# A change to a kernel

A Trainium2 kernel in raw Bass. Each change is traced through the code before it is run; then its result is given, and at the end why.

## The inputs

From the reference program:

~~~python
D_MODEL = 1024
BATCH = 1
SEQ = 512
DEPTH = 2
N_MEM = 256
N_HEADS = 4
HEAD_DIM = 64
BRANCH_W = N_HEADS * HEAD_DIM
N_BRANCH = 5
ROPE_THETA = 500000.0
ROT_64 = 16
ROT_32 = 8
Q_BLOCK = 128
IDX_HEADS = 8
IDX_DIM = 32
TOPK_MAX = 256
MOBA_BLOCK = 256
MOBA_TOPK = 3
MOBA_Q_CHUNK = 64
DIFF_DIM = 32
Q_LORA = 256
KV_LORA = 128
MLA_NOPE = 64
MLA_ROPE = 32
MLA_V = 64
DN_ALPHA = (2 * DEPTH) ** 0.25
DN_BETA = (8 * DEPTH) ** -0.25
LN_EPS = 1e-5
RMS_EPS = 1e-6
IN_LAYOUT = (
    ("a_q", BRANCH_W), ("a_k", BRANCH_W), ("a_v", BRANCH_W),
    ("i_q", IDX_HEADS * IDX_DIM), ("i_k", IDX_DIM), ("i_w", IDX_HEADS),
    ("b_q", BRANCH_W), ("b_k", BRANCH_W), ("b_v", BRANCH_W),
    ("c_q", BRANCH_W), ("c_k", BRANCH_W), ("c_v", BRANCH_W),
    ("d_cq", Q_LORA), ("d_ckv", KV_LORA), ("d_kr", MLA_ROPE),
    ("e_q", BRANCH_W),
    ("z", N_BRANCH * BRANCH_W),
    ("g", N_BRANCH * D_MODEL),
)
IN_WIDTH = sum(s for _, s in IN_LAYOUT)
def setup_inputs(seed: int = 0) -> dict:
    key = jax.random.key(seed)
    ks = jax.random.split(key, 16)
    f32 = jnp.float32
    def nrm(k, shape, scale):
        return jax.random.normal(k, shape, f32) * scale
    return {
        "x": nrm(ks[0], (BATCH, SEQ, D_MODEL), 1.0),
        "mem": nrm(ks[1], (BATCH, N_MEM, D_MODEL), 1.0),
        "ln0_g": 1.0 + nrm(ks[2], (D_MODEL,), 0.02),
        "ln0_b": nrm(ks[3], (D_MODEL,), 0.02),
        "w_in": nrm(ks[4], (DEPTH, D_MODEL, IN_WIDTH), D_MODEL ** -0.5),
        "mla_q_norm": 1.0 + nrm(ks[5], (DEPTH, Q_LORA), 0.02),
        "w_uq": nrm(ks[6], (DEPTH, Q_LORA, N_HEADS * (MLA_NOPE + MLA_ROPE)), Q_LORA ** -0.5),
        "mla_kv_norm": 1.0 + nrm(ks[7], (DEPTH, KV_LORA), 0.02),
        "w_ukv": nrm(ks[8], (DEPTH, KV_LORA, N_HEADS * (MLA_NOPE + MLA_V)), KV_LORA ** -0.5),
        "diff_lam": nrm(ks[9], (DEPTH, 4, DIFF_DIM), 0.1),
        "diff_norm": 1.0 + nrm(ks[10], (DEPTH, 2 * DIFF_DIM), 0.02),
        "w_mem_kv": nrm(ks[11], (DEPTH, D_MODEL, 2 * BRANCH_W), D_MODEL ** -0.5),
        "w_branch": nrm(ks[12], (DEPTH, N_BRANCH, BRANCH_W, D_MODEL), BRANCH_W ** -0.5 * DN_BETA),
        "w_out": nrm(ks[13], (DEPTH, D_MODEL, D_MODEL), D_MODEL ** -0.5 * DN_BETA),
        "ln_g": 1.0 + nrm(ks[14], (DEPTH, D_MODEL), 0.02),
        "ln_b": nrm(ks[15], (DEPTH, D_MODEL), 0.02),
    }
def setup_inputs(seed=0):
    import zlib
    import numpy as np
    out = dict(_drawn_inputs(seed))
    spreads = {}
    factors = {'mem': 7.104,
     'ln0_g': 2.775,
     'ln0_b': 2.668,
     'mla_q_norm': 8.0,
     'w_uq': 5.112,
     'mla_kv_norm': 8.0,
     'w_ukv': 3.924,
     'diff_lam': 8.0,
     'diff_norm': 8.0,
     'w_mem_kv': 6.735}
    for name, (base, spread) in spreads.items():
        noise = np.random.default_rng([zlib.crc32(name.encode()), seed]).standard_normal(out[name].shape)
        drawn = base * np.exp(spread * noise) if base else spread * noise
        out[name] = __import__('jax').numpy.asarray(drawn.astype(out[name].dtype))
    for name, factor in factors.items():
        out[name] = (out[name] * factor).astype(out[name].dtype)
    return out
~~~

## The kernel

This version passes the check below. Parts that the changes do not touch are left out, as marked.

~~~python
from contextlib import ExitStack
import numpy as np
import concourse.bass as bass
from concourse import mybir
F32 = mybir.dt.float32
F32R = mybir.dt.float32r
ALU = mybir.AluOpType
ACT = mybir.ActivationFunctionType
AX = mybir.AxisListType
P = 128
D = 1024
T = 512
DEPTH = 2
NT = T // P
KD = D // P
MEM = 256
NH = 4
HD = 64
BW = NH * HD
N_BRANCH = 5
IH, ID = 8, 32
TOPK = min(256, T // 4)
ROUNDS = TOPK // 8
QL, KVL = 256, 128
MR = 32
ROPE_THETA = 500000.0
ALPHA = (2 * DEPTH) ** 0.25
LN_EPS = 1e-5
RMS_EPS = 1e-6
MASKED = -1.0e30
TAKEN = -3.0e38
NAMES = [("a_q", BW), ("a_k", BW), ("a_v", BW), ("i_q", IH * ID), ("i_k", ID), ("i_w", IH),
         ("b_q", BW), ("b_k", BW), ("b_v", BW), ("c_q", BW), ("c_k", BW), ("c_v", BW),
         ("d_cq", QL), ("d_ckv", KVL), ("d_kr", MR), ("e_q", BW), ("z", N_BRANCH * BW), ("g", N_BRANCH * D)]
OFF = {}
_at = 0
for _n, _w in NAMES:
    OFF[_n] = _at
    _at += _w
IN_WIDTH = _at
BRANCH = {b: i for i, b in enumerate("ABCDE")}
SCALE = {"A": HD ** -0.5, "B": HD ** -0.5, "C": (HD // 2) ** -0.5, "D": (HD + MR) ** -0.5, "E": HD ** -0.5}
UNITS = NT * NH
CHUNKS = {
    "E": [(OFF["e_q"], BW), (OFF["z"] + 4 * BW, BW)],
    "IX": [(OFF["i_q"], IH * ID + ID + IH)],
    "A1": [(OFF["a_v"], BW), (OFF["z"], BW)], "A0": [(OFF["a_q"], 2 * BW)],
    "B1": [(OFF["b_v"], BW), (OFF["z"] + BW, BW)], "B0": [(OFF["b_q"], 2 * BW)],
    "C1": [(OFF["c_v"], BW), (OFF["z"] + 2 * BW, BW)], "C0": [(OFF["c_q"], 2 * BW)],
    "D0": [(OFF["d_cq"], QL + KVL + MR)], "D1": [(OFF["z"] + 3 * BW, BW)],
}
for _b in "ABCDE":
    for _c in range(2):
        CHUNKS[f"g{_b}{_c}"] = [(OFF["g"] + BRANCH[_b] * D + _c * 512, 512)]
WIDTH = {c: sum(w for _, w in r) for c, r in CHUNKS.items()}
WIDTH["O0"] = WIDTH["O1"] = 512
WIDTH["DU"] = 640
ORDER = ["IX", "E", "A1", "A0", "B1", "B0", "gE0", "gE1", "gB0", "gB1", "C0", "C1", "gA0", "gA1",
         "D0", "D1", "DU", "gC0", "gC1", "gD0", "gD1", "O0", "O1"]
LAG_T, LAG_V = 2, 3
WIDE = "AD"
def prep_steps(b, j):
    if b == "D":
        return [("qt", b, j), ("ev", b, j)]
    return ([("qt", b, j // 2)] if j % 2 == 0 else []) + [("ev", b, j)]
def att_steps(b):
    if b in WIDE:
        return wide_steps(b)
    out = [] if b == "E" else [[("qt", b, 0)]] + [[x, ("er",) + x[1:]] for j in range(2) for x in prep_steps(b, j) if x[0] == "ev"] + [[]]
    if b == "D":
        out = [[("qt", b, 0)], [("ev", b, 0)], [("er", b, 0), ("qt", b, 1)], [("ev", b, 1)], [("er", b, 1)], []]
    for i in range(UNITS + LAG_V):
        out.append([("V", b, i - LAG_V)] if i >= LAG_V else [])
        if i >= LAG_V and (i - LAG_V) % NT == NT - 1:
            out[-1].append(("fo", b, (i - LAG_V) // NT))
        if 0 <= i - LAG_T < UNITS:
            out[-1].append(("T", b, i - LAG_T))
        out.append([("S", b, i)] if i < UNITS else [])
        if b != "E" and i in (4, 8):
            out[-1] += prep_steps(b, 1 + i // 4)
        if b != "E" and i in (5, 9):
            out[-2].append(("er", b, 1 + i // 4))
        if i >= LAG_V and (i - LAG_V) % NT == NT - 1:
            out[-1].append(("fin", b, (i - LAG_V) // NT))
    return out
def wide_steps(b):
    if b == "D":
        out = [[("qt", b, 0)], [("ev", b, 0)], [("er", b, 0), ("qt", b, 1)], [("ev", b, 1)], [("er", b, 1)], [("vs", b, 0), ("vr", b, 0)]]
    else:
        out = [[("qt", b, 0)], [("ev", b, 0), ("er", b, 0)], [("ev", b, 1), ("er", b, 1)], [("vs", b, 0), ("vr", b, 0)]]
    for i in range(UNITS + LAG_V + 1):
        first, second = [], []
        u = i - LAG_V
        j = u // NT
        if 0 <= u < UNITS and u % 2 == 1:
            first.append(("V", b, u))
        if 0 <= i - LAG_T < UNITS:
            first.append(("T", b, i - LAG_T))
            second.append(("pr", b, i - LAG_T))
        if u >= NT and u % NT == 0:
            first.append(("fa", b, j - 1))
            if j < NH:
                second.append(("vr", b, j))
        if i < UNITS:
            second.append(("S", b, i))
        if i in (4, 8):
            second += prep_steps(b, 1 + i // 4)
        if i in (5, 9):
            first.append(("er", b, 1 + i // 4))
        if 0 <= u < UNITS and u % NT == NT - 2:
            second.append(("fin", b, j))
        if 0 <= u < UNITS and u % NT == NT - 1:
            second += [("fo", b, j)] + ([("vs", b, j + 1)] if j + 1 < NH else [])
        if i == 12:
            second.append(("zj", b, 0))
        if u == UNITS:
            second.append(("zj", b, 1))
        out += [first, second]
    return out
def diff_operands():
    parts = [("C", j, m, part) for j in range(2) for m in range(2) for part in range(2)]
    return [[("qt", "C", 0)], [("ev",) + parts[0]]] + [[("er",) + a, ("ev",) + b] for a, b in zip(parts, parts[1:])] + [[("er",) + parts[-1]]]
def diff_steps():
    out, early = [], {}
    for j in range(2, NH):
        for n in range(4):
            at = 2 * (4 * j - 4) + 1 + n
            early.setdefault(at, []).append(("ev", "C", j) + divmod(n, 2))
            early.setdefault(at + 1, []).insert(0, ("er", "C", j) + divmod(n, 2))
    for i in range(UNITS + 3):
        first, second = [], []
        if 0 <= i - 3 < UNITS:
            first.append(("V", "C", i - 3))
            if (i - 3) % NT == NT - 1:
                first.append(("fo", "C", (i - 3) // NT))
        if i >= 7 and i % NT == 3 or i == UNITS + 2:
            second.append(("fin", "C", (i - 4) // NT if i % NT == 3 else NH - 1))
        if 0 <= i - 2 < UNITS:
            first.append(("T", "C", i - 2))
        if i < UNITS:
            first.append(("S", "C", 2 * i))
            second.insert(0, ("S", "C", 2 * i + 1))
        if 0 <= i - 1 < UNITS:
            first.append(("W", i - 1))
        if i == 3:
            second.append(("qt", "C", 1))
        out += [first + early.get(2 * i, []), second + early.get(2 * i + 1, [])]
    return out
PLACES = [
    ("zero halves", ("B1", 3, 0), ("B1", 3, 0), 0.0),
    ("index transposes", ("E", 0, 3), ("E", 2, 1), 0.0),
    ("E queries", ("A1", 0, 0), ("A1", 2, 0), 0.0),
    ("E attention", ("A1", 2, 0), ("B1", 1, 2), 0.0),
    ("index scores", ("E", 2, 2), ("A0", 2, 1), 0.0),
    ("top of tile 1", ("A0", 0, 2), ("B1", 0, 3), 0.0),
    ("top of tile 2", ("B1", 1, 0), ("B0", 3, 0), 0.0),
    ("E out", ("B1", 2, 0), ("B1", 2, 2), 0.0),
    ("A rotations", ("B0", 0, 0), ("B0", 2, 3), 0.0),
    ("B attention", ("gE0", 1, 0), ("gE1", 3, 3), 0.0),
    ("top of tile 3", ("gE0", 2, 0), ("gE1", 3, 4), 0.0),
    ("B out", ("gE1", 3, 4), ("gB0", 0, 1), 0.0),
    ("norm gains", ("gB0", 1, 0), ("gB0", 1, 0), 0.0),
    ("A attention", ("gB0", 0, 2), ("C0", 1, 2), 0.0),
    ("A out", ("C0", 1, 3), ("C0", 2, 2), 0.0),
    ("lambda", ("gB0", 2, 0), ("gB0", 2, 0), 0.0),
    ("C operands", ("C1", 0, 3), ("C1", 2, 3), 0.0),
    ("C attention", ("C1", 3, 0), ("D0", 3, 1), 0.0),
    ("D norms", ("D0", 3, 1), ("D1", 0, 2), 0.0),
    ("roots and C norms", ("D1", 1, 0), ("D1", 2, 3), 0.0),
    ("D latents", ("D1", 1, 1), ("D1", 3, 1), 0.0),
    ("C out", ("gC0", 0, 0), ("gC0", 0, 2), 0.0),
    ("D attention", ("gC0", 0, 3), ("gC1", 3, 3), 0.0),
    ("D out", ("gC1", 3, 4), ("gD0", 0, 1), 0.0),
]
def units(c):
    return 1 if c == "DU" else 4
WEIGHTS = [(c, u) for c in ORDER for u in range(units(c))]
def parts(c):
    return 5 if c[0] == "g" else 4
def width(group):
    c = group[0]
    return 512 if c[0] == "g" else WIDTH[c]
def size(c):
    return 10 * P if c[0] == "g" else 2 * WIDTH[c]
def plan():
    groups = []
    for c in ORDER:
        order = [(u, t) for u in range(units(c)) for t in range(parts(c))]
        if c == "IX":
            order = [(0, 0), (1, 0), (0, 1), (1, 1), (2, 0), (2, 1), (0, 2), (1, 2), (2, 2), (0, 3), (1, 3), (2, 3)] + [(3, t) for t in range(NT)]
        elif c == "O1":
            order = [(0, t) for t in range(NT)] + [(1, 0), (1, 1), (2, 0), (3, 0), (2, 1), (3, 1)] + [(u, t) for t in (2, 3) for u in range(1, 4)]
        groups += [(c, u, t) for u, t in order]
    at = {g: i for i, g in enumerate(groups)}
    extra = [[] for _ in groups]
    split_at = {}
    def spread(steps, first, last, bend=0.0):
        a, b = at[first], at[last]
        total, place, passed = sum(width(g) for g in groups[a:b + 1]), a, 0
        for i, s in enumerate(steps):
            x = i / len(steps)
            while passed + width(groups[place]) <= total * ((1 - bend) * x + bend * x * x) + 1e-6:
                passed += width(groups[place])
                place += 1
            extra[place].extend(s)
    for old, new in zip(WEIGHTS, WEIGHTS[3:]):
        split_at[at[old + (parts(old[0]) - 1,)]] = [("split",) + new]
    splits = [("split",) + w for w in WEIGHTS[:3]]
    start = [("ln0", 0, part) for part in ("sums", "scale", "gain")]
    start += [("ln0", 1, "sums"), splits[0], ("ln0", 1, "scale"), ("ln0", 1, "gain"), ("mkv", 0), ("xj", 0, 0), ("xj", 0, 1), ("ez",),
              splits[1], ("ln0", 2, "sums"), ("ln0", 2, "scale"), ("ln0", 3, "sums"), ("ln0", 2, "gain"), ("mkv", 1), ("mv",),
              ("xj", 1, 0), ("xj", 1, 1), ("ln0", 3, "scale"), splits[2]]
    extra[at[(ORDER[0], 1, 1)]] += [("xj", 2, 0), ("xj", 2, 1), ("ln0", 3, "gain")]
    extra[at[(ORDER[0], 2, 2)]] += [("xj", 3, 0), ("xj", 3, 1)]
    extra[at[(ORDER[0], 0, 3)]].append(("ek",))
    def tiles(*kind):
        return [[kind + (t,)] for t in range(NT)]
    idx = [[("I", t, h)] for t in range(1, NT) for h in range(IH)]
    tops = [[[(kind, t, r)] for r in range(ROUNDS) for kind in ("top", "take")] for t in range(NT)]
    steps_of = {
        "index transposes": tiles("ixj"), "index scores": idx, "top of tile 1": tops[1],
        "top of tile 2": tops[2], "top of tile 3": tops[3] + [[("KB",)]], "zero halves": [[("kz",)]],
        "E queries": [[("qt", "E", 0)], [("ev", "E", 0), ("ev", "E", 1)], [("er", "E", 0)], [("er", "E", 1)], [("qt", "E", 1)], [("ev", "E", 2), ("ev", "E", 3)], [("er", "E", 2)], [("er", "E", 3)]],
        "E attention": att_steps("E"), "A attention": att_steps("A"), "B attention": att_steps("B"),
        "C operands": diff_operands(), "C attention": diff_steps(), "D attention": att_steps("D"),
        "A rotations": tiles("rot"), "D norms": tiles("rms"), "D latents": tiles("cj"),
        "roots and C norms": [[("R",)]] + [[("F", j)] for j in range(NH)],
        "norm gains": [[("prm",)]], "lambda": [[("lam",)]],
    }
    for b in "EBACD":
        steps_of[f"{b} out"] = [[("yj", b, k)] for k in range(2)]
    for name, first, last, bend in PLACES:
        spread(steps_of[name], first, last, bend)
    for i in range(3):
        extra[at[("gD1", 3, i)]] += [("mj", 2 * i), ("mj", 2 * i + 1)]
    extra[at[("O0", 0, 0)]] += [("mj", 6), ("mj", 7)]
    extra[at[("O1", 2, 1)]].append(("l1", 0))
    extra[at[("O1", 3, 1)]] += [("l2", 0), ("l1", 1)]
    extra[at[("O1", 3, 2)]].append(("l2", 1))
    for t in (2, 3):
        extra[at[("O1", 3, t)]] += [("l1", t), ("l2", t)]
    steps = list(start)
    for i, (g, more) in enumerate(zip(groups, extra)):
        steps.append(("grp",) + g)
        n = next((n for n, s in enumerate(more) if s[0] == "S"), len(more))
        steps += more[:n] + split_at.get(i, []) + more[n:]
    return steps
PLAN = plan()
def loads():
    out = []
    for c in ORDER:
        if c == "gB1":
            out.append(("prm", 0))
        out += [(c, u) for u in range(units(c))]
    return out
LOADS = loads()
NRAW, NW = 3, 3
UNIT = 10 * P
PIECE = 320
BIASED = 2
assert len(LOADS) % NRAW == 0
C_ID, C_EPS = 0, P
C_RE = C_EPS + 2
C_MASK = C_RE + 1
C_ROPE = C_MASK + T
R64, R32, RM = 0, 32, 48
ROPE_W = 48 + 2 * MR
C_LAM = C_ROPE + NT * ROPE_W
C_N = C_LAM + 2 * DEPTH
def constants():
    c = np.zeros((P, C_N), np.float32)
    p = np.arange(P)
    c[:, C_MASK + T - P:C_MASK + T] = np.where(p[None, :] <= p[:, None], 0.0, MASKED)
    c[:, C_ID:C_ID + P] = np.eye(P)
    for t in range(NT):
        pos = (t * P + p).astype(np.float32)
        for off, rot in ((R64, 16), (R32, 8), (RM, MR)):
            inv = np.float32(ROPE_THETA) ** (-np.arange(0, rot, 2, dtype=np.float32) / np.float32(rot))
            ang = pos[:, None] * inv[None, :].astype(np.float32)
            co, si = np.cos(ang), np.sin(ang)
            at = C_ROPE + t * ROPE_W + off
            c[:, at:at + 2 * rot] = np.concatenate([co, co, -si, si], 1)
    for layer in range(DEPTH):
        init = 0.8 - 0.6 * float(np.exp(-0.3 * layer))
        c[:, C_LAM + layer] = -init
        c[:, C_LAM + DEPTH + layer] = (1.0 - init) * 0.5
    c[:, C_EPS] = LN_EPS
    c[:, C_EPS + 1] = LN_EPS / ALPHA ** 2
    c[:, C_RE] = RMS_EPS
    return c
class Tally:
    def __init__(self, sem, known):
        self.sem, self.n, self.now, self.known = sem, 0, 0, known
    def place(self, layer, key):
        return key if key[0] == "first" else (layer,) + key
    def step(self, key, by=1):
        self.n += by
        self.known.setdefault(self.place(self.now, key), self.n)
        return by
    def layer(self, layer):
        self.now = layer
    def at(self, layer, key):
        return self.known.get(self.place(layer, key), 1)
def build(nc, known, x, mem, ln0_g, ln0_b, w_in, mla_q_norm, w_uq, mla_kv_norm, w_ukv, diff_lam,
          diff_norm, w_mem_kv, w_branch, w_out, ln_g, ln_b, consts, out):
    with ExitStack() as ctx:
        def sb(name, shape, dt=F32):
            return ctx.enter_context(nc.sbuf_tensor(name, shape, dt))
        def tally(name):
            return Tally(ctx.enter_context(nc.semaphore(name)), known.setdefault(name, {}))
        X = sb("residual", [P, NT, D])
        XTH = sb("stationary_head", [P, KD, T], F32R)
        XTL = sb("stationary_rest", [P, KD, T], F32R)
        M = sb("merged", [P, NT, D])
        MK_RAW = M[:].rearrange("p t d -> p (t d)").rearrange("p (s k n) -> p s k n", s=2, k=4)
        MT = M[:].rearrange("p t d -> p (t d)").rearrange("p (b n) -> p b n", b=KD)
        RAW = sb("raw_weights", [P, NRAW, UNIT])
        WH = sb("weights_head", [P, NW, UNIT], F32R)
        WL = sb("weights_rest", [P, NW, UNIT], F32R)
        ST0 = sb("staged_features", [P, NT, 512])
        ST1 = sb("staged_features_2", [P, NT, 512])
        MEMT = ST1[:].rearrange("p t n -> p (t n)").rearrange("p (k n) -> p k n", k=KD)
        VZ = sb("values_and_gates", [P, 2, NT, 512])
        KC = sb("mla_keys", [P, NT, NH, HD + MR])
        TL = sb("score_operands", [P, 9, T], F32R)
        KLZ = sb("key_rests", [P, 2, T], F32R)
        YTH = sb("branch_out_T_head", [P, 2, T], F32R)
        YTL = sb("branch_out_T_rest", [P, 2, T], F32R)
        IX_STAGE = M[:, :, 0:(IH + 1) * 3 * ID].rearrange("p t (h r c) -> p t h r c", h=IH + 1, r=3)
        IX_Q = [None, YTH, YTL, KLZ]
        IX_K = TL[:, 8, :]
        SM = sb("probabilities", [P, 2, T])
        PT = sb("probabilities_T", [P, T])
        PL = sb("probabilities_T_rest", [P, 2 * T], F32R)
        TH = sb("activated", [P, 2, 512])
        SC_W = [0, 0, 2 * P, 5 * P]
        SC = sb("index_scores", [P, 9 * P])
        IW = sb("index_weights", [P, NT, IH])
        LN_IN = VZ[:, 0, :, :].rearrange("p t n -> p (t n)")
        MEM_IN = VZ[:, 1, :, :].rearrange("p t n -> p (t n)").rearrange("p (t d) -> p t d", t=2)
        MV = sb("memory_values", [P, 2, BW])
        PRM_N = QL + KVL + HD + 4 * ID
        PRM = sb("layer_norms", [P, PRM_N])
        CN = sb("consts_sb", [P, C_N])
        JNK = KC[:, 0].rearrange("p h c -> p (h c)")[:, 0:QL]
        DS = sb("vector_scratch", [P, 512])
        DF = sb("diff_out", [P, BW])
        MAPS = [SM[:, 0, :], SM[:, 1, :], SC[:, 0:T], SC[:, T:2 * T]]
        CF = sb("map_factors", [P, 4])
        NMX = sb("negated_maxima", [P, 4])
        RS = sb("row_sums", [P, 2, 8])
        RI = sb("reciprocals", [P, 8])
        DEV = sb("deviations", [P, NT])
        MS = sb("mla_norm_sums", [P, NT, 4])
        CS = sb("diff_norm_sums", [P, 2, NH, NT])
        BNS = sb("half_tile_stats", [P, NT, 12])
        BN = sb("norm_stats", [P, 16])
        LAM = sb("lambdas", [P, 8])
        DN = PRM[:, QL + KVL:QL + KVL + HD]
        TOP = sb("top_eight", [P, 8])
        SPILL = nc.dram_tensor("memory_T_kept", (P, KD * MEM), F32, kind="Internal").ap()
        G = [ctx.enter_context(nc.psum_tensor(f"product{i}", [P, 512], F32)) for i in range(NT)]
        U = ctx.enter_context(nc.psum_tensor("branch_product", [P, 512], F32))
        S = ctx.enter_context(nc.psum_tensor("scores", [P, 512], F32))
        TP = ctx.enter_context(nc.psum_tensor("transposed", [P, 512], F32))
        O = ctx.enter_context(nc.psum_tensor("context", [P, 512], F32))
# ... lines 367 to 401 left out
        final = tally("branch_tile_ready")
# ... lines 403 to 411 left out
        def new_layer(mine, layer):
            for c in mine:
                c.layer(layer)
        ident = CN[:, C_ID:C_ID + P]
        def mask(w):
            return CN[:, C_MASK + T - w:C_MASK + T]
        def rope(t, off, half):
            at = C_ROPE + t * ROPE_W + off
            return CN[:, at:at + 2 * half], CN[:, at + 2 * half:at + 3 * half], CN[:, at + 3 * half:at + 4 * half]
        def raw_slot(item):
            return LOADS.index(item) % NRAW
        def w_slot(L, item):
            return (L * len(WEIGHTS) + WEIGHTS.index(item)) % NW
        def unread(engine, L, item):
            i = WEIGHTS.index(item) - NW
            if L == 0 and i < 0:
                return
# ... lines 429 to 437 left out
        def unit(b, u):
            j, t = divmod(u, NT)
            return t, j, MEM if b == "E" else (t + 1) * P
        def score_unit(b, u):
            return unit(b, u // 2 if b == "C" else u)
        def staged(b):
            return ST0 if b in "AD" else ST1
        def rows(j):
            r = HD * (j % 2)
            return slice(r, r + HD), slice(HD - r, 2 * HD - r)
        def probs(b, u):
            return MAPS[u % 4] if b == "C" else MAPS[u % 2]
        def y_bank(k):
            return ("TP", TP) if k == 0 else ("U", U)
        def l_bank(t):
            return ("TP", TP) if t % 2 == 0 else ("U", U)
        def du_banks(t):
            return {1: (("U", U), ("TP", TP)), 2: (("G2", G[2]), ("G3", G[3]))}.get(t, (("S", S), ("O", O)))
        def qt_banks(b, e):
            if b == "E":
                return ("TP", TP), None
            if b == "C" and e == 0:
                return ("U", U), ("O", O)
            return ("G2", G[2]), ("G3", G[3])
        def prep_source(b, j):
            if b == "E":
                return TP, None, 0
            if b == "C":
                (_, qs), (_, ks) = qt_banks(b, j // 2)
                return qs, ks, HD * (j % 2)
            return G[2], G[3], 0 if b == "D" else HD * (j % 2)
        def wide(b):
            if b == "D":
                ph, pl = KLZ[:].rearrange("p a n -> p (a n)"), PL[:]
            else:
                ph, pl = (TL[:, a:a + 2, :].rearrange("p a n -> p (a n)") for a in (4, 6))
            return [x.rearrange("p (i n) -> p i n", i=NT) for x in (ph, pl)] + [TL[:, 8, :].rearrange("p (i c d) -> p i c d", i=NT, c=2)]
        def z_bank(k):
            return ("G2", G[2]) if k == 0 else ("TP", TP)
        def y_rows(k):
            return PT if k == 0 else DS
        def vz(b):
            return 0 if b in "AC" else 1
        def before(key_step):
            same = [s for s in PLAN if s[0] == key_step[0]]
            i = same.index(key_step)
            return same[i - 1] if i else None
        block = ctx.enter_context(nc.Block())
        @block.sync
        def _(sp):
            def load_x(t):
                sp.dma_start(X[:, t, :], x[0, t * P:(t + 1) * P, :]).then_inc(x_in[t].sem, x_in[t].step(("first", t), 16))
            def load_mk(L, i):
                sp.dma_start(MK_RAW[:, i // 2, 2 * (i % 2):2 * (i % 2) + 2], w_mem_kv[L, i * 256:(i + 1) * 256, :].rearrange(
                    "(k p) n -> p k n", p=P)).then_inc(mk_in[i].sem, mk_in[i].step(("mk",), 16))
# ... lines 493 to 584 left out
        def _(pool):
            th_n = [0]
            def offset(L, t, key, b, gained=gained, normed=normed):
                pool.wait_ge(gained.sem, gained.at(L, key))
                for i in range(4):
                    part = slice(i * 256, (i + 1) * 256)
                    ins = nc.gpsimd.tensor_tensor(X[:, t, part], X[:, t, part], b[:, part], ALU.add)
                ins.then_inc(normed.sem, normed.step(key))
            for L in range(DEPTH):
                new_layer([lo_done, normed, prm_copied, merged], L)
                for step in PLAN:
# ... lines 596 to 600 left out
                    if step[0] == "prm":
# ... lines 602 to 605 left out
                        nc.gpsimd.tensor_copy(PRM[:], RAW[:, raw_slot(("prm", 0)), 0:PRM_N]).then_inc(prm_copied.sem, prm_copied.step(("prm",)))
                    if step[0] == "I" or step[0] == "grp" and (step[1] in ("E", "A1", "B1", "C1", "D1") and step[2] == 3
                                                               or step[1][0] == "g" and step[3] == 4):
                        s = th_n[0] % 2
# ... lines 610 to 634 left out
        def _(pe):
            freed = {}
            def claim(bank):
                if bank in freed:
                    c, L, key = freed.pop(bank)
                    pe.wait_ge(c.sem, c.at(L, key))
            def product3(dst, sh, sl, mh, ml, start, stop):
                nc.tensor.matmul(dst, sh, mh, start=start, stop=False)
                nc.tensor.matmul(dst, sh, ml, start=False, stop=False)
                return nc.tensor.matmul(dst, sl, mh, start=False, stop=stop)
# ... lines 645 to 654 left out
            for L in range(DEPTH):
                new_layer([gemm, u_done, s_done, t_done, v_done, m_done], L)
                for step in PLAN:
                    kind = step[0]
                    if kind == "grp":
# ... lines 660 to 711 left out
                        if u == 3:
                            if c in ("A0", "B0", "C0", "IX"):
                                freed[f"G{t}"] = (copied, L, (c, t))
                            elif c[0] == "O":
# ... lines 716 to 814 left out
                            pe.wait_ge(copied.sem, copied.at(L, ("E", NT - 1)))
# ... lines 816 to 917 left out
        def _(act):
            th_n = [0]
            th_users = []
            def th_slot(L, key):
                n = th_n[0]
                if n >= 2:
                    Lo, ko = th_users[n - 2]
                    done = merged if ko[0][0] == "g" and ko[0][1] != "E" else used
                    act.wait_ge(done.sem, done.at(Lo, ko))
                th_n[0] += 1
                th_users.append((L, key))
                return n % 2
            def copy(dst, src, scale=1.0):
                return nc.scalar.activation(dst, src, ACT.Copy, scale=scale)
            def chain(ins):
                ins.then_inc(a_chain.sem, a_chain.step(("n",)))
                act.wait_ge(a_chain.sem, a_chain.n)
            def normalize(L, t, key, summed=summed, scaled=scaled):
                act.wait_ge(summed.sem, summed.at(L, key + ("scale",)))
                nc.scalar.activation(X[:, t, :], X[:, t, :], ACT.Identity, bias=BN[:, 4 * t + 3:4 * t + 4],
                                     scale=BN[:, 4 * t + 2:4 * t + 3]).then_inc(scaled.sem, scaled.step(key))
# ... lines 939 to 943 left out
            for L in range(DEPTH):
                new_layer([head, act_out, copied, exped, moved, rooted, scaled, squared, a_chain], L)
                for step in PLAN:
# ... lines 947 to 1023 left out
                            act.wait_ge(s_done.sem, s_done.at(L, ("S", b, 8 * (j - 2) + 7 if b == "C" else 4 * (j - 2) + 3)))
# ... lines 1025 to 1041 left out
                            copy(TL[r, 4 + j if b == "E" else 2 * (j % 2), :], qs[r, :]).then_inc(moved.sem, moved.step(("evq", b, j)))
# ... lines 1043 to 1078 left out
                    elif kind == "grp":
# ... lines 1080 to 1082 left out
                        if c == "DU":
# ... lines 1084 to 1089 left out
                            copy(KC[:, t, :, 0:HD], kv[:, :, 0:HD], MS[:, t, 3:4]).then_inc(copied.sem, copied.step(("dk", t)))
                        elif c in ("A0", "B0", "C0"):
                            act.wait_ge(gemm.sem, gemm.at(L, (c, 3, t)))
                            if c == "B0" and t == 0 and L == 0:
                                act.wait_ge(spilled.sem, spilled.at(0, ("first",)))
                            copy(staged(c[0])[:, t, :], G[t][:]).then_inc(copied.sem, copied.step((c, t)))
                        elif c == "IX":
                            act.wait_ge(gemm.sem, gemm.at(L, (c, 3, t)))
                            copy(IW[:, t, :], G[t][:, 288:296], scale=(IH * ID) ** -0.5).then_inc(copied.sem, copied.step(("iw", t)))
                            copy(ST0[:, t, 0:288], G[t][:, 0:288]).then_inc(copied.sem, copied.step((c, t)))
                        elif c in ("E", "A1", "B1", "C1", "D1"):
                            s = th_slot(L, (c, t))
                            act.wait_ge(gemm.sem, gemm.at(L, (c, 3, t)))
# ... lines 1103 to 1125 left out
        def _(dve):
            th_n = [0]
            latest = []
            def note(tally, key):
                latest[:] = [tally, tally.n + 1]
                return tally.step(key)
            def settle():
                if latest:
                    dve.wait_ge(latest[0].sem, latest[1])
            def go(ins):
                ins.then_inc(v_chain.sem, v_chain.step(("n",)))
            def chain(ins):
                ins.then_inc(v_chain.sem, v_chain.step(("n",)))
                dve.wait_ge(v_chain.sem, v_chain.n)
# ... lines 1140 to 1155 left out
            def half_stats(t, j):
                return nc.vector.bn_stats(BNS[:, t, 6 * j:6 * j + 6], X[:, t, j * 512:(j + 1) * 512])
            def stats(t, key, summed=summed):
                chain(half_stats(t, 1))
                nc.vector.bn_aggr(BN[:, 4 * t:4 * t + 2], BNS[:, t, :]).then_inc(summed.sem, note(summed, key))
            def scale(L, t, root_key, key, rooted=rooted, summed=summed):
                dve.wait_ge(rooted.sem, rooted.at(L, root_key))
                chain(nc.vector.reciprocal(BN[:, 4 * t + 2:4 * t + 3], DEV[:, t:t + 1]))
                nc.vector.scalar_tensor_tensor(out=BN[:, 4 * t + 3:4 * t + 4], in0=BN[:, 4 * t:4 * t + 1], scalar=-1.0,
                                               in1=BN[:, 4 * t + 2:4 * t + 3], op0=ALU.mult,
                                               op1=ALU.mult).then_inc(summed.sem, note(summed, key + ("scale",)))
            def gain(L, t, key, g, scaled=scaled, gained=gained):
                dve.wait_ge(scaled.sem, scaled.at(L, key))
                nc.vector.tensor_tensor(X[:, t, :], X[:, t, :], g, ALU.mult).then_inc(gained.sem, note(gained, key))
            def bias(t):
                dve.wait_ge(gained0.sem, gained0.at(0, ("first", t)))
                nc.vector.tensor_tensor(X[:, t, :], X[:, t, :], LN_IN[:, D:2 * D],
                                        ALU.add).then_inc(gained0.sem, note(gained0, ("first", "biased", t)))
            dve.wait_ge(ident_in.sem, ident_in.at(0, ("first", "i")))
            for L in range(DEPTH):
                new_layer([masked, joined, topped, inverted, used, gated, roped, final, rest, summed, residual, gained, v_chain], L)
                for step in PLAN:
# ... lines 1178 to 1198 left out
                    elif kind == "rot":
                        t = step[1]
                        dve.wait_ge(copied.sem, copied.at(L, ("A0", t)))
                        rotate(ST0[:, t, :].rearrange("p (h c) -> p h c", h=8), 8, 8, t, R64, ("A0", t))
                    elif kind == "rms":
                        t = step[1]
# ... lines 1205 to 1309 left out
                        dve.wait_ge(s_done.sem, s_done.at(L, ("I", NT - 1, IH - 1)))
# ... lines 1311 to 1338 left out
                    elif kind == "I":
# ... lines 1340 to 1347 left out
                            dve.wait_ge(used.sem, used.at(L, ("I", t, h - 1)))
                            nc.vector.scalar_tensor_tensor(out=dst, in0=TH[:, s, 0:w], scalar=IW[:, t, h:h + 1], in1=dst,
                                                           op0=ALU.mult, op1=ALU.add).then_inc(used.sem, note(used, step))
                        if h == IH - 1:
                            dve.wait_ge(used.sem, used.at(L, step))
                            chain(nc.vector.tensor_tensor(dst[:, t * P:w], dst[:, t * P:w], mask(P), ALU.add))
                    elif kind in ("top", "take"):
                        _, t, r = step
                        dst = SC[:, SC_W[t]:SC_W[t] + (t + 1) * P]
                        if kind == "take":
                            dve.wait_ge(topped.sem, topped.at(L, ("top", t, r)))
                            ins = nc.vector.match_replace(dst, TOP[:], dst, TAKEN)
                        else:
# ... lines 1361 to 1444 left out
                    elif kind == "grp":
# ... lines 1446 to 1448 left out
                        if c == "DU":
# ... lines 1450 to 1452 left out
                            rotate(ST0[:, t, 0:384].rearrange("p (h c) -> p h c", h=NH)[:, :, HD:HD + MR], NH, MR // 2, t, RM, ("dq", t))
                        elif c == "B0":
                            dve.wait_ge(copied.sem, copied.at(L, (c, t)))
                            rotate(staged(c[0])[:, t, :].rearrange("p (h c) -> p h c", h=8), 8, 8, t, R64, (c, t))
# ... lines 1457 to 1459 left out
                        elif c == "IX":
# ... lines 1461 to 1468 left out
                            nc.vector.tensor_tensor(st_r[:, IH, 1, :], x9[:, IH, :], stage[:, IH, 0, :],
                                                    ALU.subtract).then_inc(roped.sem, note(roped, (c, t)))
                        elif c in ("E", "A1", "B1", "C1", "D1"):
                            s = th_n[0] % 2
                            th_n[0] += 1
# ... lines 1474 to 1507 left out
_INS = ["x", "mem", "ln0_g", "ln0_b", "w_in", "mla_q_norm", "w_uq", "mla_kv_norm", "w_ukv", "diff_lam",
        "diff_norm", "w_mem_kv", "w_branch", "w_out", "ln_g", "ln_b"]
def kernel(**inputs):
# ... lines 1511 to 1517 left out
    for _ in range(2):
        nc = _bacc.Bacc("TRN2", target_bir_lowering=False, num_devices=1)
        args = [nc.dram_tensor(name, a.shape, _mybir.dt.from_np(a.dtype), kind="ExternalInput").ap()
                for name, a in arrays.items()]
        args.append(nc.dram_tensor("out_0_dram", (1, T, D), _mybir.dt.float32, kind="ExternalOutput").ap())
# ... lines 1523 to 1526 left out
~~~

## The check

Each version is built for the chip and then run in the instruction-level simulator with its race detector on. The run must end, and the outputs must be finite and agree with the reference within bounds. A version can fail by a data race, a semaphore race, a deadlock, NaN or inf, wrong values, a read of memory that it has not written, or a refusal by the build. The simulator fills memory that was never written with NaN and refuses most reads of bytes that still belong to an earlier tile.

## Change 1, to the kernel above

~~~diff
--- before.py
+++ after.py
@@ -149,12 +149,12 @@
 PLACES = [
     ("zero halves", ("B1", 3, 0), ("B1", 3, 0), 0.0),
     ("index transposes", ("E", 0, 3), ("E", 2, 1), 0.0),
-    ("E queries", ("A1", 0, 0), ("A1", 2, 0), 0.0),
-    ("E attention", ("A1", 2, 0), ("B1", 1, 2), 0.0),
+    ("E queries", ("A1", 1, 0), ("A1", 3, 0), 0.0),
+    ("E attention", ("A0", 0, 0), ("B0", 1, 2), 0.0),
     ("index scores", ("E", 2, 2), ("A0", 2, 1), 0.0),
     ("top of tile 1", ("A0", 0, 2), ("B1", 0, 3), 0.0),
     ("top of tile 2", ("B1", 1, 0), ("B0", 3, 0), 0.0),
-    ("E out", ("B1", 2, 0), ("B1", 2, 2), 0.0),
+    ("E out", ("B0", 2, 0), ("B0", 2, 2), 0.0),
     ("A rotations", ("B0", 0, 0), ("B0", 2, 3), 0.0),
     ("B attention", ("gE0", 1, 0), ("gE1", 3, 3), 0.0),
     ("top of tile 3", ("gE0", 2, 0), ("gE1", 3, 4), 0.0),
~~~

### Trace

1. The diff has one hunk, in `PLACES`.
   - "E queries" moves from ("A1",0,0)–("A1",2,0) to ("A1",1,0)–("A1",3,0). Touched: bank TP, slots `TL[.., 4+j]`, reads of `VZ[:, 1]`.
   - "E attention" moves from ("A1",2,0)–("B1",1,2) to ("A0",0,0)–("B0",1,2). Touched: S, TP, O, the probabilities, and `VZ[:, vz("E")]`.
   - "E out" moves from ("B1",2,0)–("B1",2,2) to ("B0",2,0)–("B0",2,2). Touched: `y_bank` TP/U, `YTH`, `YTL`.
   - No shape, tile or semaphore is added.

2. Placement of the queries. `ORDER` begins IX, E, A1, A0, B1, B0. The eight query steps spread over A1 (1,0) to (3,0), nine groups of width 512, at places 0, 1, 2, 3, 4, 5, 6, 7. They all end before A0 (0,0), so attention still follows its queries. `pe.wait_ge(copied.sem, copied.at(L, ("E", NT - 1)))` names an E chunk that is earlier in the plan. This move closes.

3. Staged queries. `staged("B")` is `ST1`. The B0 copy into `staged(c[0])[:, t, :]` occurs at B0 unit 3, long after the last `qt` in A1. No overwrite arises there.

4. Placement of attention. `att_steps("E")` has no prefix and gives two lists for each i in 0..18, so 38 steps. The new span is 16 groups of A0, 16 of B1 and 7 of B0: 39 groups of 512 columns. Step k lands at place floor(39k/38).
   - `fin` for j is in the second list of i = 6, 10, 14, 18, which is k = 13, 21, 29, 37.
   - Places are 13, 21, 29, 37, which are A0 (3,1), B1 (1,1), B1 (3,1), B0 (1,1).
   - Before the change the span had 31 groups, and the last `fin` was at place 30, B1 (1,2).

5. Does anything that E needs die in that longer span? `vz(b)` is `0 if b in "AC" else 1`, so E and B share plane 1 of `values_and_gates`. The chunk "E" carries `(OFF["z"] + 4 * BW, BW)` and "B1" carries b_v and `(OFF["z"] + BW, BW)`. The branch `elif c in ("E", "A1", "B1", "C1", "D1")` on ACT and DVE processes each at unit 3. The bodies after `th_slot` are partly left out; the buffer's name and `vz` leave plane 1 as the home of both gates.

6. Run of B1 unit 3. Groups B1 (3,0)..(3,3) are places 28..31 of the span. Extras follow their group, so `("fin","E",2)` follows B1 (3,1), where tiles 0 and 1 already carry B's gates. `("fin","E",3)` at B0 (1,1) follows all four tiles. In the old plan every E `fin` and both E `yj` came before B1 (3,0). The overlap is therefore new.

7. Could a wait intervene instead? A wait in the B1 branch on E's `final` or on E's `yj` would stand on ACT or DVE ahead of the E steps that fulfil it. `Tally.at` takes the value known from the first build, so such a forward wait would hang. Is one needed in the passing code? The printed line there is `act.wait_ge(gemm.sem, gemm.at(L, (c, 3, t)))`. Old E `yj` on PE preceded the B1 unit 3 matmuls, and the Trainium skill's TensorE page states that MATMULs start and complete in program order. So the gemm wait already ordered the overwrite after PE's readers, and a dedicated wait is not necessary. The unprinted lines cannot exclude one.

8. Consequence without such a wait: DVE walks the plan in order, stores B's gate, then applies E's `fin` to plane 1. E's last two heads take sigmoid-type gates built from branch B's z, or, if `fin` writes there in place, B also loses its gates. All bytes are finite and written. The error covers whole heads of a merged branch in both layers, far above rounding.

9. Remaining places. `YTH`, `YTL` and `KLZ` hold index queries until "index scores" end at A0 (2,1); E out now is later still, and B attention starts at gE0 (1,0), after B0 (2,1) where the second `yj` falls. PE bank claims pop `freed` in plan order, so they follow the move. "kz" at B1 (3,0) clears `KLZ`, and E's printed operand slot is `TL[r, 4 + j]`. No earlier fault shows.

10. Weighing: the shared gate plane is overwritten before E's last heads are gated, on every schedule that runs. Wrong values rank first; a hang is the alternative if an unseen B1 wait names an E step. The forecast is wrong values.

Verdict before the run: it gives wrong values (chance of passing: 5 in 100).

### Result

The version failed with a data race.

~~~text
RaceCondition: Single-core race (core 0)
READ(values_and_gates) without proper synchronization with prior op WRITE(values_and_gates) which is DVE instruction #201, but this READ is only synchronized with DVE instructions through #199.
Prior Instruction I-12539 : DVE TensorScalarPtr wait:S[product_copied]>=28 out=[dt.float32@values_and_gates_set+2816:[[4096, 128], [1, 256]]] in=[dt.float32@activated_set+512:[[1024, 128], [1, 256]], 1, dt.float32@product1_set+256:[[512, 128], [1, 256]]] op0=AluOpType.add reverse0=False op1=AluOpType.mult reverse1=False apply_transpose=False is_tensor_scalar_addr=False is_scalar_tensor_tensor=True is_tensor_tensor_scan=False negate_second_output=False  update:S[activated_used]++1
Current Instruction I-12544 : DVE TensorScalarPtr wait:S[activated_used]>=8 out=[dt.float32@values_and_gates_set+2432:[[4096, 128], [512, 4], [1, 64]]] in=[dt.float32@diff_out_set:[[256, 128], [1, 256]], 0.5, dt.float32@values_and_gates_set+2432:[[4096, 128], [512, 4], [1, 64]]] op0=AluOpType.mult reverse0=False op1=AluOpType.mult reverse1=False apply_transpose=False is_tensor_scalar_addr=False is_scalar_tensor_tensor=True is_tensor_tensor_scan=False negate_second_output=False  update:S[branch_tile_ready]++1
~~~

## Trying a fix

Steps 6 and 8 found this. Offset 2816 is plane 1, tile 1, column 256: the B1 gate from `product1`. Offset 2432 is column 384: `fin` of head 2. The end of "E attention" and "E out" must precede B1 (3,0); the later starts can stay.

~~~diff
--- before.py
+++ after.py
@@ -151,9 +151,9 @@
     ("index transposes", ("E", 0, 3), ("E", 2, 1), 0.0),
     ("E queries", ("A1", 1, 0), ("A1", 3, 0), 0.0),
-    ("E attention", ("A0", 0, 0), ("B0", 1, 2), 0.0),
+    ("E attention", ("A0", 0, 0), ("B1", 1, 2), 0.0),
     ("index scores", ("E", 2, 2), ("A0", 2, 1), 0.0),
     ("top of tile 1", ("A0", 0, 2), ("B1", 0, 3), 0.0),
     ("top of tile 2", ("B1", 1, 0), ("B0", 3, 0), 0.0),
-    ("E out", ("B0", 2, 0), ("B0", 2, 2), 0.0),
+    ("E out", ("B1", 2, 0), ("B1", 2, 2), 0.0),
     ("A rotations", ("B0", 0, 0), ("B0", 2, 3), 0.0),
     ("B attention", ("gE0", 1, 0), ("gE1", 3, 3), 0.0),
~~~

The 38 lists now span 23 groups, so `fin` lands at places 7, 12, 17 and 22; the last is B1 (1,2), and both `yj` follow before B1 (3,0). Plane 1 is then free for the gates of B. At most two lists share a group, hence at most one S step. The new risk is the denser interleaving with index scores in A0, but the waits go by keys and the order inside the branch is kept. A pass is likely. Chance of passing: 88 in 100.

The patched version passed the check.

The pass confirms that E's gates are used before those of B replace them; the patched version was not run on a chip. The bodies of E's `fin` and `yj` are left out, so the claim that the waits still hold in the denser plan rests on the run. It cures the fault with no wait added, keeps the later queries and attention start, and gives up attention's later end and the later "E out". "Steps 6 and 8 found this" is half true: step 8 expects the write and read in order, where the message finds them unsynchronized.

## Why change 1 failed

One queue does not order a read after a write: the message applies that rule, and the Trainium skill's VectorE page says that the DRAIN does not make a same-engine read-after-write safe. Before the change, each E `fin` stood ahead of B's gate writes and needed only E's gates from plane 1. A chip is harmed too: even if the write lands in time, E's head takes B's gates for tiles 0 and 1, and the in-place product spoils B's gates (not run).

The trace in hindsight. Step 8 went wrong: "DVE walks the plan in order, stores B's gate, then applies E's `fin` to plane 1". It took queue order as completion order. Steps 4 to 6 had found the right instructions and places, but never asked which wait joins them. Step 6's "tiles 0 and 1 already carry B's gates" makes the same slip: the message leaves the write of tile 1 unordered with the read. The printed DVE code shows the need: in the "I" branch, an accumulation on the same engine waits with `dve.wait_ge(used.sem, used.at(L, ("I", t, h - 1)))`, and `chain` waits after its own instruction. A `fin` planned for E's gates had no reason to await B1's later increments, so a race should have ranked above wrong values.

Step 8 also understated the damage. "E's last two heads" omits heads 0 and 1: the message shows `fin` writing in place, so B1's gate writes cover those finished products before `yj` at B0. For head 2, only the gate writes of tiles 0 and 1 stand ahead of `fin` in the queue. Step 10's "Wrong values rank first" follows from the same slip. The arithmetic of steps 2 and 4 recounts correctly, and the patched version needed only an earlier end for the attention and for "E out".

To carry over. When a schedule change moves a reader past a later writer of a shared buffer, check which semaphore value the reader awaits, even with both on VectorE; a missing wait is a race before the wrong contents are compared. Where the reader needs the older contents, a wait on the writer would end the race and leave the values wrong; the read has to come before the write.
